# A change to a kernel

A Trainium2 kernel in raw Bass. Each change is traced through the code before it is run; then its result is given, and at the end why.

## The inputs

From the reference program:

~~~python
D_MODEL = 1024
BATCH = 1
SEQ = 1024
DEPTH = 1
DEC_BATCH = 8
DEC_SEQ = 8
PAST_LEN = 8192
PAGE_SIZE = 128
RW_HEAD = 64
RW_HEADS = D_MODEL // 128
RW_DIM = RW_HEADS * RW_HEAD
RW_DECAY_LORA = 64
RW_A_LORA = 64
RW_GATE_LORA = 128
RW_LN_EPS = 64e-5
RW_COLS = 3 * RW_DIM + RW_DECAY_LORA + RW_A_LORA + RW_GATE_LORA
SSM_DIM = D_MODEL
SSM_HEAD = 64
SSM_HEADS = SSM_DIM // SSM_HEAD
SSM_GROUPS = 2
SSM_STATE = 128
SSM_CONV = 4
SSM_CHUNK = 128
SSM_CONV_DIM = SSM_DIM + 2 * SSM_GROUPS * SSM_STATE
SSM_COLS = SSM_DIM + SSM_CONV_DIM + SSM_HEADS
GATE_COLS = 2 * D_MODEL
IN_COLS = RW_COLS + SSM_COLS + GATE_COLS
PEER_HEADS = 8
PEER_NKEYS = 128
PEER_EXPERTS = PEER_NKEYS * PEER_NKEYS
PEER_TOPK = 16
PEER_DKEY = 256
PEER_BLOCK = 128
NORM_EPS = 1e-6
kernel_name = 'rwkv7_mamba2_peer_hybrid_step'
~~~

The reference program's inputs, by name, type and shape:

~~~text
x_prompt: float32 [1, 1024, 1024]
x_sample: float32 [8, 8, 1024]
c_prompt: float32 [1, 1024]
c_sample: float32 [8, 1024]
state_shift: float32 [1, 8, 1024]
state_wkv: float32 [1, 8, 8, 64, 64]
state_conv: float32 [1, 8, 3, 1536]
state_ssm: float32 [1, 8, 16, 64, 128]
w_ada: float32 [1, 1024, 6144]
b_ada: float32 [1, 6144]
norm1_g: float32 [1, 1024]
w_in: float32 [1, 1024, 6416]
rw_mu: float32 [1, 1792]
rw_w0: float32 [1, 512]
rw_w2: float32 [1, 64, 512]
rw_a0: float32 [1, 512]
rw_a2: float32 [1, 64, 512]
rw_g2: float32 [1, 128, 512]
rw_k_k: float32 [1, 512]
rw_k_a: float32 [1, 512]
rw_r_k: float32 [1, 8, 64]
rw_ln_w: float32 [1, 512]
rw_ln_b: float32 [1, 512]
ssm_conv_w: float32 [1, 4, 1536]
ssm_conv_b: float32 [1, 1536]
ssm_dt_bias: float32 [1, 16]
ssm_A_log: float32 [1, 16]
ssm_D: float32 [1, 16]
ssm_norm_w: float32 [1, 1024]
w_pa: float32 [1, 512, 1024]
w_pb: float32 [1, 1024, 1024]
w_out: float32 [1, 1024, 1024]
norm2_g: float32 [1, 1024]
peer_wq: float32 [1, 1024, 2048]
peer_keys: float32 [1, 8, 2, 128, 128]
peer_u: float32 [1, 16384, 1024]
peer_v: float32 [1, 16384, 1024]
final_g: float32 [1024]
w_ada_f: float32 [1024, 2048]
b_ada_f: float32 [2048]
~~~

## The kernel

This version passes the check below. Parts that the changes do not touch are left out, as marked.

~~~python
from contextlib import ExitStack
import numpy as np
import concourse.bass as bass
from concourse import mybir
F32 = mybir.dt.float32
F32R = mybir.dt.float32r
I32 = mybir.dt.int32
U32 = mybir.dt.uint32
ALU = mybir.AluOpType
ACT = mybir.ActivationFunctionType
AX = mybir.AxisListType
P = 128
D = 1024
KC = D // P
SEQ = 1024
NSEQ, DSEQ = 8, 8
T = SEQ + NSEQ * DSEQ
# ... lines 18 to 22 left out
NPAIR = RDIM // P
SH, SD, SG, SN = 16, 64, 2, 128
# ... lines 25 to 36 left out
PH, NK, TOPK = 8, 128, 16
# ... lines 38 to 58 left out
BANKED_AT = 224
TOK_CHUNKS_BANKED = ((0, 512 - BANKED_AT), (512 - BANKED_AT, 1024 - BANKED_AT), (1024 - BANKED_AT, T))
class Progress:
    def __init__(self, sem, *steps, lead=1):
        self.sem, self.steps, self.n, self.lead = sem, list(steps), len(steps), lead
# ... lines 64 to 69 left out
    def done(self, step, rounds=0):
        return rounds * self.n + self.steps.index(step) + 1
# ... lines 72 to 89 left out
class Core:
    def __init__(self, nc, ctx, io):
        self.nc, self.ctx, self.io, self.sems, self.old = nc, ctx, io, [], []
    def sem(self, name):
        self.sems.append(self.nc.alloc_semaphore(name=name))
        return self.sems[-1]
# ... lines 96 to 101 left out
    def twin(self, name, shape, at=None):
        if at is None:
            at = self.nc.sbuf_base - 4 * int(np.prod(shape[1:]))
        return self.nc.alloc_sbuf_tensor_at(name, shape, dtype=F32R, offset=at)
    def lasting(self, name, shape, dt=F32):
        return self.ctx.enter_context(self.nc.sbuf_tensor(name, shape, dt))
ADA_FIRST = 16
ADA_STEP = (64 - ADA_FIRST) // NCH
def scale_gain(k, at, g, tiles=slice(0, 8)):
# ... lines 111 to 114 left out
def phase_start(k, pj, low_at):
    nc, io = k.nc, k.io
    NSMP = NSEQ * DSEQ
    xh, xl = pj.xh, pj.xl
    with ExitStack() as ctx:
        sb = lambda n, s, dt=F32: ctx.enter_context(nc.sbuf_tensor(n, s, dt))
# ... lines 121 to 126 left out
        sq = nc.alloc_sbuf_tensor_at("norm1_sq", [P, 4, T], dtype=F32, offset=low_at)
# ... lines 128 to 135 left out
        s_w = [k.sem(f"ada_w{i}_loaded") for i in range(2)]
# ... lines 137 to 148 left out
        s_sq = k.sem("norm1_square_done")
        s_add = k.sem("norm1_square_added")
# ... lines 151 to 165 left out
        with nc.Block() as block:
# ... lines 167 to 319 left out
            def _(dve):
# ... lines 321 to 350 left out
                def low(kc):
# ... lines 352 to 409 left out
        self.whole, self.size, self.at = whole, size, 0
# ... lines 411 to 419 left out
class Projection:
# ... lines 421 to 423 left out
        sb = lambda n, s, dt=F32: ctx.enter_context(nc.sbuf_tensor(n, s, dt))
        self.w = [sb(f"in_w{i}", [P, KC, P]) for i in range(2)]
        self.wh, self.wl = ([sb(f"in_w_{n}{i}", [P, KC, P], F32R) for i in range(2)] for n in ("high", "low"))
# ... lines 427 to 429 left out
        self.s_w = [k.sem(f"in_w{i}_loaded") for i in range(2)]
# ... lines 431 to 445 left out
    def split(self, pool, raw, high, low, count):
        g = self.k.nc.gpsimd
        g.tensor_copy(high[:, :, :], raw[:, :, :]).then_inc(self.s_high, 1)
        pool.wait_ge(self.s_high, count + 1)
        g.tensor_tensor(low[:, :, :], raw[:, :, :], high[:, :, :].bitcast(F32), ALU.subtract).then_inc(self.s_low, 1)
# ... lines 451 to 455 left out
        for kc in blocks:
# ... lines 457 to 481 left out
    def pool_side(self, pool):
        io = self.k.io
        def split(t, parity, earlier):
            pool.wait_ge(self.s_w[parity], 16 * earlier + 16)
            pool.wait_ge(self.s_high, one)
            pool.reg_alu(one, one, 1, ALU.max)
            self.split(pool, self.w[parity], self.wh[parity], self.wl[parity], t)
# ... lines 489 to 508 left out
def phase_inputs(k, pj):
    nc, io = k.nc, k.io
    with ExitStack() as ctx:
# ... lines 512 to 522 left out
        dkeep, dtx, ex, sq, poly = (c_.take(SH, T) for n in range(5))
# ... lines 524 to 539 left out
        s_out = [k.sem(f"cv_out{i}_stored") for i in range(2)]
# ... lines 541 to 551 left out
        s_w = k.sem("rwp_weights_loaded")
# ... lines 553 to 555 left out
        PE = Progress(k.sem("rwp_pe"), "gate", "zw", "za", "norm", "bonus")
        AC = Progress(k.sem("rwp_act"), "gate", "sw", "a", "lam", "linv", "lprev", "ln", "rn")
        DV = Progress(k.sem("rwp_dve"), "sub", "mix", "kkr", "sq", "cs", "csx", "norm_floor", "am", "kp", "kk",
                      "b", "rk", "ends", "outs", "bonus")
# ... lines 560 to 564 left out
        with nc.Block() as block:
# ... lines 566 to 624 left out
            def _(pe):
# ... lines 626 to 630 left out
                def product(lhsT, rhs, step):
                    for a0, b0 in TOK_CHUNKS_BANKED:
                        mm = nc.tensor.matmul(pa[:, a0:b0], lhsT, rhs[:, a0:b0], start=True, stop=True)
                    mm.then_inc(*PE.inc(step))
# ... lines 635 to 649 left out
                            pe.wait_ge(DV.sem, DV.now("sq", r))
# ... lines 651 to 832 left out
                    v.tensor_tensor(rn, kk, kk, ALU.mult).then_inc(*DV.inc("sq"))
# ... lines 834 to 926 left out
        sb = lambda n, s: ctx.enter_context(k.nc.sbuf_tensor(f"{tag}_{n}{h}", s, F32))
# ... lines 928 to 931 left out
        self.tmp = other.tmp if other else sb("tmp", [P, NPAIR, 2, CL])
# ... lines 933 to 935 left out
    nc, PE, AC, DV, h = k.nc, b.PE, b.AC, b.DV, ch.h
# ... lines 937 to 952 left out
        mm = nc.tensor.matmul(four(BANK_M)[rows, p_, :], in5[rows, KA, p_, :], in5[rows, BT, p_, :], start=True, stop=True)
# ... lines 954 to 979 left out
    nc, PE, AC, h = k.nc, b.PE, b.AC, ch.h
# ... lines 981 to 989 left out
def rw_matrix_dve(k, b, ch, kind, levels, at):
    v, PE, DV, h = k.nc.vector, b.PE, b.DV, ch.h
# ... lines 992 to 1003 left out
    tmp = ch.tmp[:, :, :, :].rearrange("p a i t -> p a (i t)")
# ... lines 1005 to 1028 left out
        sb = lambda n, s: ctx.enter_context(k.nc.sbuf_tensor(f"{tag}_{n}", s, F32))
# ... lines 1030 to 1035 left out
        self.PE = Progress(k.sem(f"{tag}_pe"), *in_turn_steps(chunks, ["mt", "m", "tok"], [["mx"], ["xmx"]], levels), *each(after_pe))
        self.AC = Progress(k.sem(f"{tag}_act"), *in_turn_steps(chunks, ["tok"], [["mx"]], levels), *each(after_act))
        self.DV = Progress(k.sem(f"{tag}_dve"), *inverse_steps(chunks, levels), *each(after_dve))
# ... lines 1039 to 1041 left out
        after = lambda *steps: [f"{s}_0" for s in steps]
        self.PE = Progress(k.sem("rws_pe"), *in_turn_steps((0,), ["mt", "m", "tok"], [["mx"], ["xmx"]], levels),
                           *after("rhs", "u", "y", "s"))
        self.AC = Progress(k.sem("rws_act"), *in_turn_steps((0,), ["tok"], [["mx"]], levels), *after("u", "y"))
        self.DV = Progress(k.sem("rws_dve"), *inverse_steps((0,), levels),
                           *after("rhs", "umask", "s_add", "s"))
# ... lines 1048 to 1056 left out
        io = self.k.io
# ... lines 1058 to 1080 left out
def phase_rw_prompt(k, rws, ssd):
    nc, io = k.nc, k.io
    BANK_Y, BANK_S, BANK_MOD = 0, 1, 2
    with ExitStack() as ctx:
        b = RwBuffers(k, ctx, "rwc", LEVELS, (0, 1), [], [], [], sets=2)
        PE, AC, DV = b.PE, b.AC, b.DV
# ... lines 1087 to 1090 left out
        sb = lambda n, s: ctx.enter_context(nc.sbuf_tensor(f"rwc_{n}", s, F32))
# ... lines 1092 to 1116 left out
        s_out = k.sem("rws_stored")
# ... lines 1118 to 1126 left out
        with nc.Block() as block:
# ... lines 1128 to 1337 left out
            def _(dve):
# ... lines 1339 to 1373 left out
                def sample_state_part():
# ... lines 1375 to 1391 left out
                    def scale(p_):
                        dve.wait_ge(s_pair_add, p_ + 1)
                        v.tensor_tensor(St[:, :, p_, :], St[:, :, p_, :], bc(k.lam_end[:, p_, NCH:NCH + NSEQ].unsqueeze(2), [P, NSEQ, CL]),
                                        ALU.mult).then_inc(s_pair_end, 1)
# ... lines 1396 to 1408 left out
def phase_ssd_prompt(k, ssd, smp, ob, d, z, S, s_out):
    nc, io = k.nc, k.io
    with ExitStack() as ctx:
        sb = lambda n, s: ctx.enter_context(nc.sbuf_tensor(f"sp_{n}", s, F32))
# ... lines 1413 to 1435 left out
        with nc.Block() as block:
            @block.sync
            def _(sp):
# ... lines 1439 to 1448 left out
                sp.dma_start(io["ssm_out"][0], S[:, :, :].rearrange("p h m -> p (h m)")).then_inc(s_out, 16)
# ... lines 1450 to 1502 left out
            def _(act):
                a = nc.scalar
                for c in range(NSC):
# ... lines 1506 to 1521 left out
                    a.activation(w[h][:, :, :], w[h][:, :, :], ACT.Exp, scale=-1.0).then_inc(*AF.inc("dec"))
# ... lines 1523 to 1572 left out
        eng.dma_start(op, zp).then_inc(k.s_z[i // 4], 16)
        eng.dma_start(os, zs).then_inc(k.s_z[i // 4], 16)
class SsdSampleInput:
# ... lines 1576 to 1583 stand in the diff
        tiles = io["xbc"][:, :, SEQ:T].rearrange("a p t -> p a t")
        for g in range(SG):
            of_group = self.inx[:, 0:KC, :].rearrange("p (i g) t -> p g i t", g=SG)[:, g]
# ... lines 1587 to 1591 left out
class FirstMergeWeights:
    def __init__(self, k):
# ... lines 1594 to 1596 left out
        self.s_w = k.sem("mg_w0_loaded")
# ... lines 1598 to 1600 left out
def phase_ssd_samples_and_post(k, smp, oa, ob, d, z, mw, s_prompt):
    nc, io = k.nc, k.io
    L = NSEQ * DSEQ
    GT = KC // SG
# ... lines 1605 to 1612 left out
    with ExitStack() as ctx:
        sb = lambda n, s: ctx.enter_context(nc.sbuf_tensor(f"ss_{n}", s, F32))
# ... lines 1615 to 1624 left out
        sq = [sb(f"square{i}", [P, SEQ]) for i in range(2)]
# ... lines 1626 to 1647 left out
        s_y = [k.sem(f"ro_y{i}_loaded") for i in range(NPAIR)]
        s_csg = k.sem("ss_cs_group_loaded")
        s_S = k.sem("ss_state_loaded")
        s_out = k.sem("ss_state_stored")
# ... lines 1652 to 1654 left out
        s_add = k.sem("ss_state_added")
# ... lines 1656 to 1662 left out
        s_sq = k.sem("so_square_done")
# ... lines 1664 to 1671 left out
        PE = Progress(k.sem("ss_pe"), "col", "bc", "x", "y", "sums")
        AC = Progress(k.sem("ss_act"), "excs", "col", "btok", "dec", "ln", "rstd")
        DV = Progress(k.sem("ss_dve"), "cb", "x", "diff", "min", "end", "ce", "xd", "w", "dx", "skip", "rs", "nw")
# ... lines 1675 to 1680 left out
        with nc.Block() as block:
            @block.sync
            def _(sp):
# ... lines 1684 to 1705 left out
                for s0 in range(0, NSEQ, 2):
                    sp.wait_ge(s_add, 2 * (s0 + 2))
                    sp.dma_start(io["ssm_out"][1 + s0:3 + s0].rearrange("s n m -> n s m"),
                                 S[:, s0:s0 + 2, :, :].rearrange("p s h m -> p s (h m)")).then_inc(s_out, 16)
                sp.wait_ge(s_prompt, 16)
                sp.wait_ge(s_out, 16 * (NSEQ // 2))
# ... lines 1712 to 1850 left out
            def _(act):
# ... lines 1852 to 1872 left out
                def rstd(step, part):
                    at(LN, step)
                    a.activation(part, part, ACT.Exp, scale=-0.5).then_inc(*RS.inc(step))
                def masked_x(s):
                    if s >= 2:
                        act.wait_ge(s_sm, 2 * (s - 1))
                    a.activation(xm[s % 2][:, :, :], xd[:, :, :], ACT.Copy, scale=k.seq_rows[:, s:s + 1]).then_inc(s_xm, 1)
                def square(i):
# ... lines 1881 to 1886 left out
                    a.activation(sq[i % 2][:, :], ob[:, i, 0:SEQ], ACT.Square).then_inc(s_sq, 1)
# ... lines 1888 to 1939 left out
                a.activation(rss[:, :, :], sample_sums, ACT.Ln, scale=1.0 / (GT * P), bias=k.const[:, 0:1]).then_inc(*AC.inc("ln"))
                rstd("so1", rs[:, 3, 0:QP])
                at(AC, "ln")
                a.activation(rss[:, :, :], rss[:, :, :], ACT.Exp, scale=-0.5).then_inc(*AC.inc("rstd"))
# ... lines 1944 to 1947 left out
            def _(dve):
# ... lines 1949 to 1964 left out
                def gate_prompt(i):
                    dve.wait_ge(s_silu, i + 1)
                    v.tensor_tensor(ob[:, i, 0:SEQ], ob[:, i, 0:SEQ], z[:, i, 0:SEQ], ALU.mult).then_inc(s_gp, 1)
                def scale(g, tiles=range(GT)):
                    at(SPR, f"so{g}")
                    dve.wait_ge(s_sq, GT * g + GT)
                    for j in [GT * g + i for i in tiles]:
                        v.scalar_tensor_tensor(out=ob[:, j, 0:SEQ], in0=ob[:, j, 0:SEQ], scalar=nw[:, j:j + 1], in1=spread_prompt,
                                               op0=ALU.mult, op1=ALU.mult).then_inc(s_n, 1)
# ... lines 1974 to 1980 left out
                def add_state(s):
                    dve.wait_ge(s_dec, s + 1)
                    for g in range(SG):
                        sv = S[:, s, GH * g:GH * g + GH, :]
                        dve.wait_ge(s_sm, 2 * s + g + 1)
                        v.tensor_tensor(sv, sv, ps[:, g, :].rearrange("p (h m) -> p h m", h=GH), ALU.add).then_inc(s_add, 1)
# ... lines 1987 to 1992 left out
                v.tensor_tensor(w[:, :, :], csg[:, :, :], bc(col[:, 1, :].unsqueeze(2), [P, GH, L]), ALU.subtract).then_inc(*DV.inc("diff"))
# ... lines 1994 to 2032 left out
                scale(1, (2,))
                add_state(7)
                scale(1, (3,))
def phase_merge(k, oa, ob, x1, xa, rounded, rstd, mw):
    nc, io = k.nc, k.io
    oa_r, ob_r, x1_r, xa_r = rounded
    as_f = lambda ap: ap.bitcast(F32)
    with ExitStack() as ctx:
        sb = lambda n, s, dt=F32: ctx.enter_context(nc.sbuf_tensor(f"mg_{n}", s, dt))
        def both(n, s):
            return sb(n, s), k.twin(f"mg_{n}_rounded", s)
        merged, merged_r = both("merged", [P, KC, T])
# ... lines 2045 to 2047 left out
        wbh = [sb(f"wb_high{i}", [P, KC, P], F32R) for i in range(2)]
        ga, ga_r = zip(*[both(f"ga{i}", [P, T]) for i in range(2)])
        gb, gb_r = zip(*[both(f"gb{i}", [P, T]) for i in range(2)])
        eight = lambda ap: ap[:, 0:D].rearrange("p (a b) -> p a b", a=KC)
# ... lines 2052 to 2058 stand in the diff
        s_wo = [k.sem(f"mg_wo{i}_loaded") for i in range(4)]
        s_wh = k.sem("mg_w_high_made")
        s_wl = k.sem("mg_w_low_made")
        s_oh = k.sem("mg_mixer_high_made")
        s_ol = k.sem("mg_mixer_low_made")
        s_mh = k.sem("mg_merged_high_made")
        s_ml = k.sem("mg_merged_low_made")
        s_g = [k.sem(f"mg_gates{i}_loaded") for i in range(2)]
        s_x = [k.sem(f"mg_x{i}_loaded") for i in range(2)]
        s_xs = [k.sem(f"mg_x1_{m}_stored") for m in range(KC)]
        s_sq = k.sem("mg_square_done")
        s_add = k.sem("mg_square_added")
# ... lines 2071 to 2073 left out
        PE = Progress(k.sem("mg_pe"), "a", "b")
        AC = Progress(k.sem("mg_act"), "ga", "gb")
        DV = Progress(k.sem("mg_dve"), "a", "b", "sum")
        s_out = k.sem("mg_out_matmul")
# ... lines 2078 to 2082 left out
        with nc.Block() as block:
            @block.sync
            def _(sp):
# ... lines 2086 to 2090 left out
                for m in range(KC):
# ... lines 2092 to 2094 left out
                    if m:
                        mw.load(sp, m, wa[h], wb[h], s_w[h])
                    if m >= 2:
                        sp.wait_ge(DV.sem, DV.done("sum", m - 2))
# ... lines 2099 to 2108 left out
                sp.wait_ge(DV.sem, DV.done("sum", KC - 1))
                load_out(2)
                load_x(1)
                load_out(3)
                for m in range(KC):
# ... lines 2114 to 2119 stand in the diff
                def low(out, raw, high, number):
                    pool.wait_ge(s_wh, number)
                    nc.gpsimd.tensor_tensor(out, raw, as_f(high), ALU.subtract).then_inc(s_wl, 1)
                for m in range(KC):
                    low(wal[m % 2][:, :, :], wa[m % 2][:, :, :], wah[m % 2][:, :, :], 2 * m + 1)
                    low(wbl[m % 2][:, :, :], wb[m % 2][:, :, :], wbh[m % 2][:, :, :], 2 * m + 2)
                for m in range(KC):
# ... lines 2127 to 2132 stand in the diff
                        for i, (w, x) in enumerate(((wh, xh), (wh, xl), (wl, xh))):
                            for a, b in TOK_CHUNKS_BANKED:
                                mm = nc.tensor.matmul(out[:, a:b], w[:, kc, :], x[:, kc, a:b], start=kc == 0 and i == 0,
                                                      stop=kc == n - 1 and i == 2)
                    return mm
                def part(out, w, x, kc, start=False, stop=False):
                    for a, b in TOK_CHUNKS_BANKED:
                        mm = nc.tensor.matmul(out[:, a:b], w[:, kc, :], x[:, kc, a:b], start=start, stop=stop)
                    return mm
                def by_high(out, wh, wl, x, n, first, number):
                    pe.wait_ge(s_wh, number)
                    for kc in range(n):
                        pe.wait_ge(s_oh, first + kc + 1)
                        part(out, wh, x, kc, start=kc == 0)
                        if kc == 0:
                            pe.wait_ge(s_wl, number)
# ... lines 2149 to 2154 left out
                by_high(pf[0], wah[0][:, :, :], wal[0][:, :, :], xa_r[:, :, :], NPAIR, 0, 1)
                by_high(pf[1], wbh[0][:, :, :], wbl[0][:, :, :], x1_r[:, :, :], KC, NPAIR, 2)
                by_low(pf[0], wah[0][:, :, :], oa_r[:, :, :], NPAIR, 0).then_inc(*PE.inc("a"))
                by_low(pf[1], wbh[0][:, :, :], ob_r[:, :, :], KC, NPAIR).then_inc(*PE.inc("b"))
                for m in range(1, KC):
                    h = m % 2
                    pe.wait_ge(s_wl, 2 * m + 1)
                    pe.wait_ge(DV.sem, DV.done("a", m - 1))
                    product(pf[0], wah[h][:, :, :], wal[h][:, :, :], xa_r[:, :, :], oa_r[:, :, :], NPAIR,
                            lambda kc: None).then_inc(*PE.inc("a"))
                    pe.wait_ge(s_wl, 2 * m + 2)
                    pe.wait_ge(DV.sem, DV.done("b", m - 1))
                    product(pf[1], wbh[h][:, :, :], wbl[h][:, :, :], x1_r[:, :, :], ob_r[:, :, :], KC,
                            lambda kc: None).then_inc(*PE.inc("b"))
                for m in range(KC):
                    pe.wait_ge(s_wl, wo_number(m))
# ... lines 2171 to 2182 stand in the diff
                copy = lambda out, in_: nc.scalar.activation(out, in_, ACT.Copy)
                def high_a(m):
                    act.wait_ge(s_w[m % 2], 32 * (m // 2 + 1))
                    copy(wah[m % 2][:, :, :], wa[m % 2][:, :, :]).then_inc(s_wh, 1)
                def high_b(m):
                    act.wait_ge(s_w[m % 2], 32 * (m // 2 + 1))
                    copy(wbh[m % 2][:, :, :], wb[m % 2][:, :, :]).then_inc(s_wh, 1)
                def high_out(m):
                    act.wait_ge(s_wo[m % 4], 16 * (m // 4 + 1))
                    copy(woh[m % 4], wo[m % 4]).then_inc(s_wh, 1)
# ... lines 2193 to 2198 left out
                for p_ in range(NPAIR):
                    copy(xa_r[:, p_, :], oa[:, p_, :]).then_inc(s_oh, 1)
                high_b(0)
                for kc in range(KC):
                    copy(x1_r[:, kc, :], ob[:, kc, :]).then_inc(s_oh, 1)
# ... lines 2204 to 2206 left out
                for m in range(1, KC):
                    gates(m)
                    if m + 1 < KC:
# ... lines 2210 to 2219 stand in the diff
                    act.wait_ge(s_res, 3 * m + 3)
                    if m >= 2:
                        act.wait_ge(s_add, max(1, m - 2))
                    nc.scalar.activation(sq[m % 2], x1[:, m, :], ACT.Square).then_inc(s_sq, 1)
# ... lines 2224 to 2226 left out
                nc.scalar.activation(rstd[:, :], pf[0][:, 0:T], ACT.Ln, scale=1.0 / D, bias=k.const[:, 0:1]).then_inc(s_r, 1)
                act.wait_ge(s_r, 1)
                nc.scalar.activation(rstd[:, :], rstd[:, :], ACT.Exp, scale=-0.5).then_inc(s_r, 1)
            @block.vector
            def _(dve):
                v = nc.vector
                subtract = lambda out, in0, in1: v.tensor_tensor(out, in0, in1, ALU.subtract)
                for p_ in range(NPAIR):
                    dve.wait_ge(s_oh, p_ + 1)
                    subtract(oa_r[:, p_, :], oa[:, p_, :], as_f(xa_r[:, p_, :])).then_inc(s_ol, 1)
# ... lines 2237 to 2255 stand in the diff
                        dve.wait_ge(s_add, kc - 1)
                    v.tensor_tensor(total, sq[0] if kc == 1 else total, sq[kc % 2], ALU.add).then_inc(s_add, 1)
                def scale(m):
                    a = k.mod[:, SC2 + m, :]
                    smp = token_views(x1[:, m, :])[1]
                    dve.wait_ge(s_xs[m], 16)
                    dve.wait_ge(s_sq, m + 1)
# ... lines 2263 to 2276 stand in the diff
    v = k.nc.vector
    g = k.mod[:, gate_at, :]
    (xp, xs), (yp, ys), (_, ts) = token_views(x), token_views(y), token_views(tmp)
# ... lines 2280 to 2285 left out
GTILES = 4
TG = GTILES * P
TD = T - TG
# ... lines 2289 to 2291 left out
def phase_scores(k, early, x1, rstd, xg, xd, val, idx):
    nc, io = k.nc, k.io
    NQ = 2 * PH
    with ExitStack() as ctx:
        sb = lambda n, s: ctx.enter_context(nc.sbuf_tensor(f"sc_{n}", s, F32))
# ... lines 2297 to 2299 left out
        keys = sb("keys", [P, NQ, NK])
        psq = ctx.enter_context(nc.psum_tensor("sc_psq", [P, 3, 512], F32))
        pss = ctx.enter_context(nc.psum_tensor("sc_pss", [P, 3, 512], F32))
        early.banks(ctx, "sce", 2)
        half = TD // 2
# ... lines 2305 to 2311 stand in the diff
        s_q = k.sem("sc_query_matmul")
        s_s = k.sem("sc_score_matmul")
        s_qe = k.sem("sc_query_evac")
        s_se = k.sem("sc_score_evac")
        NR = Progress(k.sem("sc_x_scaled"), "scaled", "samples")
# ... lines 2317 to 2319 left out
        parts = (("gathered", xg, slice(0, TG), slice(0, TG)), ("dense", xd, slice(0, DP), slice(TG, SEQ)),
                 ("samples", xd, slice(DP, TD), slice(SEQ, T)))
        DV = Progress(k.sem("sc_dve"), "max1", "idx1", "rep1", "max2", "idx2")
# ... lines 2323 to 2334 stand in the diff
                early.load_next(sp, 0, 0)
                for g in range(SCORE_GROUPS):
                    if g + 1 < SCORE_GROUPS:
# ... lines 2338 to 2340 left out
            def _(pool):
                early.credit(None, None, pool)
                for g in range(SCORE_GROUPS + 1):
                    early.low(pool, g, g % early.RING)
            def score(pe, i):
                pe.wait_ge(s_k, 16)
# ... lines 2347 to 2355 left out
            def _(pe):
                def product(i, out, wt, low, kc, start=False, stop=False):
                    for c, (x, a, b) in enumerate(chunks):
                        mm = nc.tensor.matmul(out[:, c, 0:b - a], wt[part_of(i)][:, kc, :], x[low][:, kc, a:b],
                                              start=start, stop=stop)
                    return mm
                first_two = ((0, psq), (1, pss))
                def by_high(i, out, kc):
# ... lines 2364 to 2367 left out
                    if kc == 0:
                        pe.wait_ge(s_wl, i + 1)
# ... lines 2370 to 2382 left out
                for i in range(2, NQ):
                    pe.wait_ge(s_wl, i + 1)
# ... lines 2385 to 2399 left out
            def _(act):
# ... lines 2401 to 2408 left out
                def split(i):
                    act.wait_ge(s_w[i % 2], 16 * (i // 2 + 1))
                    if i >= 3:
                        act.wait_ge(s_q, i - 1)
                    nc.scalar.activation(wh[part_of(i)][:, :, :], w[i % 2][:, :, :], ACT.Copy).then_inc(s_wh, 1)
                def high(kc):
                    b = k.mod[:, SH2 + kc, 0:1]
                    act.wait_ge(NR.sem, NR.done("scaled", kc))
                    for name, x, to, of in parts[0:2]:
                        nc.scalar.activation(x[0][:, kc, to], x1[:, kc, of], ACT.Identity, bias=b).then_inc(*NH.inc(name))
                    act.wait_ge(NR.sem, NR.done("samples", kc))
                    name, x, to, of = parts[2]
                    nc.scalar.activation(x[0][:, kc, to], x1[:, kc, of], ACT.Copy).then_inc(*NH.inc(name))
                early.credit(act, None, None)
                def evac(i):
                    out = pss if i == 1 else psq
                    act.wait_ge(s_q, i + 1)
                    if i >= 2:
# ... lines 2427 to 2437 stand in the diff
                evac(1)
                split(3)
                for i in range(2, NQ):
# ... lines 2441 to 2443 left out
                    if i + 2 < NQ:
                        split(i + 2)
                    else:
                        early.high(act, i + 2 - NQ, i + 2 - NQ, 0)
                    scores(i - 1)
                scores(NQ - 1)
                early.high(act, 2, 2, 0)
                early.gelu(act, 0, 0, 0)
                early.high(act, 3, 3, 0)
                early.gelu(act, 1, 1, 0)
                early.high(act, 4, 0, 1)
# ... lines 2455 to 2457 left out
            def _(dve):
                v = nc.vector
                tiles = [(j, slice(0, LAST if j == NTILE - 1 else P)) for j in range(NTILE)]
                def split(i):
                    dve.wait_ge(s_wh, i + 1)
                    at = part_of(i)
                    v.tensor_tensor(wl[at][:, :, :], w[i % 2][:, :, :], wh[at][:, :, :].bitcast(F32), ALU.subtract).then_inc(s_wl, 1)
                def scaled(kc):
                    b = k.mod[:, SH2 + kc, :]
                    smp = token_views(x1[:, kc, :])[1]
                    v.tensor_tensor(x1[:, kc, :], x1[:, kc, :], rstd[:, :], ALU.mult).then_inc(*NR.inc("scaled"))
                    dve.wait_ge(NR.sem, NR.done("scaled", kc))
                    v.tensor_tensor(smp, smp, bc(b[:, 1:NCOND].unsqueeze(2), [P, NSEQ, DSEQ]), ALU.add).then_inc(*NR.inc("samples"))
                def low(kc):
                    b = k.mod[:, SH2 + kc, 0:1]
                    for name, x, to, of in parts:
                        dve.wait_ge(NH.sem, NH.done(name, kc))
                        high = x[0][:, kc, to].bitcast(F32)
                        if name == "samples":
                            op = v.tensor_tensor(x[1][:, kc, to], x1[:, kc, of], high, ALU.subtract)
                        else:
                            op = v.scalar_tensor_tensor(out=x[1][:, kc, to], in0=x1[:, kc, of], scalar=b, in1=high,
# ... lines 2480 to 2490 stand in the diff
                    if kc == KC - 2:
                        split(2)
                for i in range(NQ):
                    s_, top, rest = sc[i % 2], slice(0, 8), slice(8, 16)
                    def done(step):
                        dve.wait_ge(DV.sem, DV.done(step, i))
                    if i + 3 < NQ:
                        split(i + 3)
# ... lines 2499 to 2532 left out
def group_products(nc, out, wh, wl, x, a, b):
    passes = [(w, half, kc) for kc in range(KC) for w, half in ((wh, x[0]), (wh, x[1]), (wl, x[0]))]
    for n, (w, half, kc) in enumerate(passes):
        yield nc.tensor.matmul(out[:, 0:b - a], w[:, kc, :], half[:, kc, a:b], start=n == 0, stop=n == len(passes) - 1)
class EarlyGroups:
# ... lines 2538 to 2540 left out
    def __init__(self, k, count):
        self.k, self.count = k, count
        self.s_u = [k.sem(f"eg_u{i}_loaded") for i in range(2)]
        self.s_st = [k.sem(f"eg_act{i}_stored") for i in range(2)]
        self.PU = Progress(k.sem("eg_u_products"), "all")
        self.GE = Progress(k.sem("eg_gelu"), "all", lead=self.RING)
        self.UH = Progress(k.sem("eg_u_high"), "all")
        self.UL = Progress(k.sem("eg_u_low"), "all")
    def shared_buffers(self, ctx):
        sb = lambda n, dt=F32: ctx.enter_context(self.k.nc.sbuf_tensor(f"eg_{n}", [P, KC, P], dt))
        self.u = [sb(f"u{i}") for i in range(2)]
        self.uh = [sb(f"u_high{i}", F32R) for i in range(2)]
        self.ul = [sb(f"u_low{i}", F32R) for i in range(2)]
    def buffers(self, ctx, x):
        self.x = x
        sb = lambda n, s, dt=F32: ctx.enter_context(self.k.nc.sbuf_tensor(f"eg_{n}", s, dt))
        for i in range(2, EARLY_PARTS):
# ... lines 2558 to 2579 left out
    def store(self, sp, g, par):
# ... lines 2581 to 2583 left out
        sp.dma_start(row[:, ROW_V + D:ROW], self.out[par % 2][:, ROW_V:TG]).then_inc(self.s_st[par % 2], 16)
# ... lines 2585 to 2599 left out
    def high(self, act, g, par, number):
        if self.exists(g):
            act.wait_ge(self.s_u[par % 2], 16 * self.pair(par, number) + 16)
            self.k.nc.scalar.activation(self.uh[self.part(g, par)][:, :, :], self.u[par % 2][:, :, :], ACT.Copy).then_inc(*self.UH.inc("all"))
    def low(self, pool, g, par):
        if self.exists(g):
            pool.wait_ge(self.UH.sem, self.UH.now("all", g))
            at = self.part(g, par)
            self.k.nc.gpsimd.tensor_tensor(self.ul[at][:, :, :], self.u[par % 2][:, :, :], self.uh[at][:, :, :].bitcast(F32),
                                           ALU.subtract).then_inc(*self.UL.inc("all"))
# ... lines 2610 to 2612 left out
        at = self.part(g, par)
        for mm in group_products(self.k.nc, self.ps[par], self.uh[at], self.ul[at], self.x, 0, TG):
# ... lines 2615 to 2627 left out
def phase_topk(k, early, val, idx, selT, where, gates):
    nc = k.nc
    NQ, K2 = 2 * PH, TOPK * TOPK
    HK = PH * TOPK
    with ExitStack() as ctx:
        sb = lambda n, s, dt=F32: ctx.enter_context(nc.sbuf_tensor(f"tk_{n}", s, dt))
# ... lines 2634 to 2637 left out
        ab = sb("ab", [P, 2, HK], U32)
# ... lines 2639 to 2646 left out
        over = ctx.enter_context(nc.psum_tensor("tk_over", [P, 512], F32))
# ... lines 2648 to 2651 left out
        PE = Progress(k.sem("tk_pe"), "turned")
        common = ("idf", "cand", "cmax1", "cidx1", "crep1", "cmax2", "cidx2", "shift", "abf", "off",
                  "eq0", "pick0", "e0", "eq1", "pick1", "e1")
        DG = Progress(k.sem("tk_dve_gathered"), *common, "flat", "where", "sum", "rec", "gate")
        DD = Progress(k.sem("tk_dve_dense"), *common, "sum", "rec", "gate")
        early.banks(ctx, "tke")
        def select(v, j, jj, slot, n, DV, done, done_before):
# ... lines 2659 to 2663 left out
            v.tensor_tensor(cand[r, :, :].rearrange("p h (a b) -> p h a b", a=TOPK),
                            bc(vv[:, :, 0, :].unsqueeze(3), [n, PH, TOPK, TOPK]),
                            bc(vv[:, :, 1, :].unsqueeze(2), [n, PH, TOPK, TOPK]), ALU.add).then_inc(*DV.inc("cand"))
# ... lines 2667 to 2687 left out
            pf = pos[r, :, :].rearrange("p h a -> p (h a)")
            v.tensor_scalar(ab[r, 0, :], pf, 4, None, ALU.logical_shift_right)
            v.tensor_scalar(ab[r, 1, :], pf, TOPK - 1, None, ALU.bitwise_and).then_inc(*DV.inc("shift"))
            done(DV, "shift")
            v.tensor_copy(abf[r, :, :], ab[r, :, :]).then_inc(*DV.inc("abf"))
            v.tensor_tensor(prob[r, :, :], best[r, :, :], bc(best[r, :, 0:1], [n, PH, TOPK]), ALU.subtract).then_inc(*DV.inc("off"))
# ... lines 2694 to 2699 left out
            for side in range(2):
                v.tensor_tensor(eq[r, :, :], bc(abf[r, side, :].unsqueeze(2), [n, HK, TOPK]),
                                bc(iota_ps[r, :].unsqueeze(1), [n, HK, TOPK]), ALU.is_equal).then_inc(*DV.inc(f"eq{side}"))
# ... lines 2703 to 2718 left out
            v.tensor_reduce(ssum[r, :], prob[r, :, :], AX.X, ALU.add).then_inc(*DV.inc("sum"))
# ... lines 2720 to 2723 left out
            v.tensor_tensor(gate.rearrange("p (h a) -> p h a", h=PH), prob[r, :, :],
                            bc(ssum[r, :].unsqueeze(2), [n, PH, TOPK]), ALU.mult).then_inc(*DV.inc("gate"))
# ... lines 2726 to 2804 left out
                    def done(S_, step):
                        dve.wait_ge(S_.sem, S_.now(step, j if S_ is EX else jj))
                        dve.reg_alu(three, three, 3, ALU.max)
# ... lines 2808 to 2814 left out
def phase_spread(k, early, selT):
    nc, io = k.nc, k.io
# ... lines 2817 to 2826 left out
    with ExitStack() as ctx:
        sb = lambda n, s, dt=F32: ctx.enter_context(nc.sbuf_tensor(f"wt_{n}", s, dt))
# ... lines 2829 to 2848 left out
        PE = Progress(k.sem("wt_matmul"), *batches)
# ... lines 2850 to 2865 left out
        with nc.Block() as block:
# ... lines 2867 to 2906 left out
            def _(dve):
                v = nc.vector
                OH.credit(dve)
                def split(n, lo, hi):
                    dve.wait_ge(s_high, n)
                    w = selT[:, LOW, lo:hi]
                    v.tensor_tensor(w, w, selT[:, HIGH, lo:hi], ALU.subtract).then_inc(s_low, 1)
# ... lines 2914 to 3009 left out
def phase_experts_and_final(k, first, x, where, gates, acc, acc_tok):
    nc, io = k.nc, k.io
    with ExitStack() as ctx:
        sb = lambda n, s, dt=F32: ctx.enter_context(nc.sbuf_tensor(f"ex_{n}", s, dt))
        u, uh, ul = first.u, first.uh, first.ul
        vt = k.v_first
        vh, vl = ([[sb(f"v_{n}{s}{i}", [P, D], F32R) for i in range(2)] for s in range(2)] for n in ("high", "low"))
# ... lines 3017 to 3020 left out
        wh, wl = ([[sb(f"w_{n}{s}{i}", [P, TD], F32R) for i in range(2)] for s in range(2)] for n in ("high", "low"))
# ... lines 3022 to 3054 left out
        def over(n, shape, at):
            return nc.alloc_sbuf_tensor_at(f"fin_{n}", [P] + shape, dtype=F32, offset=at), at + 4 * int(np.prod(shape))
        xf, at = over("x", [KC, T], rows_at)
        pick, at = over("pick", [COL_TILES, P], at)
        rs, at = over("rstd", [2, QD], at)
        assert at <= rows_end, (at, rows_end)
        sq, at = over("square", [KC, TD], k.squares_at)
# ... lines 3062 to 3091 left out
        with nc.Block() as block:
# ... lines 3093 to 3240 left out
            def _(act):
                copy = lambda out, in_: nc.scalar.activation(out, in_, ACT.Copy)
# ... lines 3243 to 3290 left out
                def closing(vg):
# ... lines 3292 to 3298 left out
                    for m in range(KC):
                        at(FD, f"res_d{m}")
                        nc.scalar.activation(sq[:, m, 0:dense], xf[:, m, TG:SEQ], ACT.Square).then_inc(*FA.inc(f"square_d{m}"))
                    at(FD, "res_s")
                    nc.scalar.activation(sq[:, :, dense:TD], xf[:, :, SEQ:T], ACT.Square).then_inc(*FA.inc("square_s"))
# ... lines 3304 to 3316 left out
            def _(dve):
                v = nc.vector
                subtract = lambda out, in0, in1: v.tensor_tensor(out, in0, in1, ALU.subtract)
                def u_low(r, s):
                    dve.wait_ge(UH.sem, UH.now(f"u{s}", r))
                    subtract(ul[s][:, :, :], u[s][:, :, :], as_f32(uh[s][:, :, :])).then_inc(*UL.inc(f"u{s}"))
                def v_low(r, par, s):
                    dve.wait_ge(VH.sem, VH.now(f"v{s}", r))
                    subtract(vl[s][par][:, :], vt[s][:, :], as_f32(vh[s][par][:, :])).then_inc(*VL.inc(f"v{s}"))
# ... lines 3326 to 3329 left out
                def w_low(r, par, s):
                    dve.wait_ge(WH.sem, WH.now(f"w{s}", r))
                    subtract(wl[s][par][:, :], w[s][:, :], as_f32(wh[s][par][:, :])).then_inc(*WL.inc(f"w{s}"))
# ... lines 3333 to 3340 left out
                def slot_weight(r, par, i):
# ... lines 3342 to 3346 left out
                    v.tensor_tensor_reduce(out=rows[i][:, at:at + P], in0=rows[i][:, at:at + P], in1=k.ident[:, :],
                                           scale=gate[par][:, t, j:j + 1], scalar=0.0, op0=ALU.mult, op1=ALU.add,
                                           accum_out=wsp[:, i:i + 1]).then_inc(*WS.inc(f"x{i}"))
                def slot(r, par, i):
# ... lines 3351 to 3353 left out
                    dve.wait_ge(SX.sem, SX.back(i, GTILES, r))
# ... lines 3355 to 3421 left out
                def scale_samples():
                    at(FD, "res_s")
                    at(FP, "spread_d")
                    v.tensor_tensor(x_smp, x_smp, bc(spread_ps["d"][:, dense:TD].unsqueeze(1), [P, KC, T - SEQ]), ALU.mult).then_inc(*FD.inc("norm_s"))
# ... lines 3426 to 3461 left out
def program(nc, io):
    with ExitStack() as ctx:
        k = Core(nc, ctx, io)
        for name, shape in (("proj", (PROJ_TILES + 1, P, TX)), ("rwc", (NCH + 1, P, 5, NPAIR, CL)),
# ... lines 3466 to 3468 left out
            io[name] = nc.dram_tensor(name, shape, F32, kind="Internal").ap()
        k.copied = NK - COPY_CHUNK * NCH
        k.par = k.lasting("par", [P, NPAR])
        k.mod = k.lasting("mod", [P, 64, NCOND])
        k.ident = k.lasting("ident", [P, P])
        k.ones = k.lasting("ones", [P, P])
# ... lines 3475 to 3480 stand in the diff
            k.cT = k.lasting("cT", [P, KC, COL_TILE])
            k.fold = k.lasting("fold", [P, COL_TILE])
            k.lam_end = k.lasting("lam_end", [P, NPAIR, NCH + NSEQ])
# ... lines 3484 to 3495 left out
            with nc.sbuf_tensor("xe_high", [P, KC, TXE], F32R) as xh, nc.sbuf_tensor("xe_low", [P, KC, TXE], F32R) as xl, \
                    ExitStack() as pj_ctx:
                low_at = nc.sbuf_base - 4 * KC * TXE
# ... lines 3499 to 3505 left out
            k.s_z = [k.sem(f"ssd_z{i}_loaded") for i in range(2)]
            k.s_rw_in = [k.sem(f"ro_in{i}_loaded") for i in range(2)]
# ... lines 3508 to 3512 left out
            oa, oa_r = k.lasting("oa", [P, NPAIR, T]), k.twin("oa_rounded", [P, NPAIR, T])
            ob, ob_r = k.lasting("ob", [P, KC, T]), k.twin("ob_rounded", [P, KC, T])
            mw, smp = FirstMergeWeights(k), SsdSampleInput(k)
            with nc.sbuf_tensor("ssd_z", [P, KC, T], F32) as z, nc.sbuf_tensor("sp_state", [P, SH, SD], F32) as S:
                s_prompt = k.sem("sp_state_stored")
                with first_ctx, ssd_ctx:
# ... lines 3519 to 3524 stand in the diff
            with nc.sbuf_tensor("mg_oa_high", [P, NPAIR, T], F32, side="right") as xa:
                xa_r = k.twin("mg_oa_high_rounded", [P, NPAIR, T], nc.sbuf_top)
                phase_merge(k, oa, ob, x1, xa, (oa_r, ob_r, x1_r, xa_r), rstd, mw)
        early_ctx = ExitStack()
        with ExitStack() as mixer:
            sb = lambda n, shape, dt=F32: mixer.enter_context(nc.sbuf_tensor(n, shape, dt))
            xd = [sb(f"x_dense_{n}", [P, KC, TD], F32R) for n in ("high", "low")]
            where = sb("where", [P, GTILES, PH * TOPK], U32)
# ... lines 3533 to 3538 stand in the diff
            k.s_v_first = [k.sem(f"ex_v{s}_loaded") for s in range(2)]
            with nc.sbuf_tensor("x_gathered_high", [P, KC, TG], F32R) as xgh, \
                    nc.sbuf_tensor("x_gathered_low", [P, KC, TG], F32R) as xgl:
                xg = [xgh, xgl]
                with nc.sbuf_tensor("selT", [P, 4, TD], F32) as selT:
                    early.buffers(early_ctx, xg)
                    with nc.sbuf_tensor("val", [P, NTILE, 2 * PH, TOPK], F32) as val, \
                            nc.sbuf_tensor("idx", [P, NTILE, 2 * PH, TOPK], U32) as idx:
# ... lines 3547 to 3552 left out
            acc = sb("acc", [P, KC, TD])
            acc_tok = sb("acc_tok", [P, GTILES, D])
# ... lines 3555 to 3614 left out
    arrays, io = {}, {}
    for name, a in _arrays(inputs).items():
        arrays["in_" + name] = a
        io[name] = nc.dram_tensor("in_" + name, a.shape, _mybir.dt.from_np(a.dtype), kind="ExternalInput").ap()
    for name, shape in _OUTS.items():
        io[name] = nc.dram_tensor("out_" + name, shape, F32, kind="ExternalOutput").ap()
# ... lines 3621 to 3633 left out
~~~

## The check

Each version is built for the chip and then run in the instruction-level simulator with its race detector on. The run must end, and the outputs must be finite and agree with the reference within bounds. A version can fail by a data race, a semaphore race, a deadlock, NaN or inf, wrong values, a read of memory that it has not written, or a refusal by the build. The simulator fills memory that was never written with NaN and refuses most reads of bytes that still belong to an earlier tile.

## Change 1, to the kernel above

~~~diff
--- before.py
+++ after.py
@@ -1576,8 +1576,10 @@
     def __init__(self, k):
         L = NSEQ * DSEQ
         self.k = k
+        k.sample_input_at = k.nc.sbuf_base
         self.inx, self.rows = k.lasting("ss_in", [P, NXBC, L]), k.lasting("ss_rows", [SH, 3, L])
         self.csb = k.lasting("ss_cs_all", [P, SH, L])
+        k.sample_input_end = k.nc.sbuf_base
         self.s_in = k.sem("ss_in_loaded")
     def load(self, eng):
         io = self.k.io
@@ -2052,7 +2054,13 @@
         wo = [wb[0][:, :, :], wb[1][:, :, :], eight(ga[0]), eight(gb[0])]
         woh = [wbh[0][:, :, :], wbh[1][:, :, :], eight(ga_r[1]), eight(gb_r[1])]
         wol = [wbl[0][:, :, :], wbl[1][:, :, :], eight(ga_r[0]), eight(gb_r[0])]
-        sq, total, tmp = [oa[:, i, :] for i in range(2)], oa[:, 2, :], oa[:, 3, :]
+        sq = [ob[:, i, :] for i in range(2)]
+        over = lambda n, shape, at: nc.alloc_sbuf_tensor_at(f"mg_{n}", shape, dtype=F32, offset=at)
+        total = over("total", [P, T], k.sample_input_at)[:, :]
+        tmp = over("tmp", [P, T], k.sample_input_end - 4 * T)[:, :]
+        assert k.sample_input_end - 4 * (T - SEQ) >= k.sample_input_at + 4 * T
+        wq = [over(f"wq{i}", [P, KC, P], k.w_q_at + 4 * D * i) for i in range(2)]
+        merged_high = [xa_r[:, i, :] for i in range(NPAIR)] + [oa_r[:, i, :] for i in range(KC - NPAIR)]
         ps = [ctx.enter_context(nc.psum_tensor(f"mg_ps{i}", [P, 3, 512], F32)) for i in range(2)]
         pf = [banked(p_) for p_ in ps]
         s_w = [mw.s_w, k.sem("mg_w1_loaded")]
@@ -2114,6 +2122,9 @@
                     if m + 4 < KC:
                         sp.wait_ge(s_out, m + 1)
                         load_out(m + 4)
+                    elif m < KC - 2:
+                        i = m + 4 - KC
+                        sp.dma_start(wq[i][:, :, :], io["w_q"][i]).then_inc(k.s_wq[i], 16)
                     store(sp, m)
             @block.gpsimd
             def _(pool):
@@ -2127,6 +2138,17 @@
                     low(wol[m % 4], wo[m % 4], woh[m % 4], wo_number(m))
             @block.tensor
             def _(pe):
+                def out_product(m):
+                    out = pf[m % 2]
+                    for kc in range(KC):
+                        if m == 0:
+                            pe.wait_ge(s_ml, kc + 1)
+                        high, low = merged_high[kc], merged_r[:, kc, :]
+                        for i, (w, x) in enumerate(((woh, high), (woh, low), (wol, high))):
+                            for a, b in TOK_CHUNKS_BANKED:
+                                mm = nc.tensor.matmul(out[:, a:b], w[m % 4][:, kc, :], x[:, a:b], start=kc == 0 and i == 0,
+                                                      stop=kc == KC - 1 and i == 2)
+                    return mm
                 def product(out, wh, wl, xh, xl, n, ready):
                     for kc in range(n):
                         ready(kc)
@@ -2171,12 +2193,14 @@
                     if m >= 2:
                         pe.wait_ge(s_res, 3 * (m - 1))
                     else:
-                        pe.wait_ge(DV.sem, DV.done("sum", KC - 1))
-                    product(pf[m % 2], woh[m % 4], wol[m % 4], ob_r[:, :, :], merged_r[:, :, :], KC,
-                            lambda kc: pe.wait_ge(s_ml, kc + 1) if m == 0 else None).then_inc(s_out, 1)
-                pe.wait_ge(s_add, KC - 1)
+                        pe.wait_ge(DV.sem, DV.done("ab"[m], KC - 1))
+                    out_product(m).then_inc(s_out, 1)
+                pe.wait_ge(s_add, KC - 2)
                 for a, b in TOK_CHUNKS_BANKED:
-                    mm = nc.tensor.matmul(pf[0][:, a:b], k.ones[:, :], total[:, a:b], start=True, stop=True)
+                    nc.tensor.matmul(pf[0][:, a:b], k.ones[:, :], total[:, a:b], start=True, stop=False)
+                pe.wait_ge(s_sq, KC)
+                for a, b in TOK_CHUNKS_BANKED:
+                    mm = nc.tensor.matmul(pf[0][:, a:b], k.ones[:, :], sq[(KC - 1) % 2][:, a:b], start=False, stop=True)
                 mm.then_inc(s_sum, 1)
             @block.scalar
             def _(act):
@@ -2210,10 +2234,10 @@
                         high_a(m + 1)
                         high_b(m + 1)
                 high_out(0)
-                act.wait_ge(PE.sem, PE.done("b", KC - 1))
+                act.wait_ge(PE.sem, PE.done("a", KC - 1))
                 for kc in range(KC):
                     act.wait_ge(DV.sem, DV.done("sum", kc))
-                    copy(ob_r[:, kc, :], merged[:, kc, :]).then_inc(s_mh, 1)
+                    copy(merged_high[kc], merged[:, kc, :]).then_inc(s_mh, 1)
                 for m in range(1, 4):
                     high_out(m)
                 for m in range(KC):
@@ -2237,19 +2261,23 @@
                 for kc in range(KC):
                     dve.wait_ge(s_oh, NPAIR + kc + 1)
                     subtract(ob_r[:, kc, :], ob[:, kc, :], as_f(x1_r[:, kc, :])).then_inc(s_ol, 1)
+                def merged_low(kc):
+                    dve.wait_ge(s_mh, kc + 1)
+                    subtract(merged_r[:, kc, :], merged[:, kc, :], as_f(merged_high[kc])).then_inc(s_ml, 1)
                 for m in range(KC):
                     h = m % 2
                     dve.wait_ge(AC.sem, AC.done("ga", m))
                     dve.wait_ge(PE.sem, PE.done("a", m))
                     v.tensor_tensor(ga[h][:, :], pf[0][:, 0:T], ga[h][:, :], ALU.mult).then_inc(*DV.inc("a"))
+                    if m == KC - 1:
+                        for kc in range(KC - 1):
+                            merged_low(kc)
                     dve.wait_ge(AC.sem, AC.done("gb", m))
                     dve.wait_ge(PE.sem, PE.done("b", m))
                     v.tensor_tensor(gb[h][:, :], pf[1][:, 0:T], gb[h][:, :], ALU.mult).then_inc(*DV.inc("b"))
                     dve.wait_ge(DV.sem, DV.done("b", m))
                     v.tensor_tensor(merged[:, m, :], ga[h][:, :], gb[h][:, :], ALU.add).then_inc(*DV.inc("sum"))
-                for kc in range(KC):
-                    dve.wait_ge(s_mh, kc + 1)
-                    subtract(merged_r[:, kc, :], merged[:, kc, :], as_f(ob_r[:, kc, :])).then_inc(s_ml, 1)
+                merged_low(KC - 1)
                 def add_square(kc):
                     dve.wait_ge(s_sq, kc + 1)
                     if kc >= 2:
@@ -2263,14 +2291,13 @@
                     v.tensor_scalar(x1[:, m, 0:SEQ], x1[:, m, 0:SEQ], a[:, 0:1], None, ALU.mult).then_inc(s_a, 1)
                     v.tensor_tensor(smp, smp, bc(a[:, 1:NCOND].unsqueeze(2), [P, NSEQ, DSEQ]), ALU.mult).then_inc(s_a, 1)
                 for m in range(KC):
+                    if m >= 2:
+                        add_square(m - 1)
                     dve.wait_ge(s_out, m + 1)
                     dve.wait_ge(s_x[m // 4], 16)
                     add_gated(k, dve, x1[:, m, :], pf[m % 2][:, 0:T], tmp, GT1 + m, s_res, 3 * m)
-                    if m >= 2:
-                        add_square(m - 1)
-                        if m < KC - 1:
-                            scale(m - 2)
-                add_square(KC - 1)
+                    if 2 <= m < KC - 1:
+                        scale(m - 2)
                 for m in range(KC - 3, KC):
                     scale(m)
 def add_gated(k, dve, x, y, tmp, gate_at, sem, base):
@@ -2305,7 +2332,7 @@
         part_of = lambda i: 2 if i == 2 else i % 2
         assert EARLY_PARTS == 3
         chunks = ((xg, 0, TG), (xd, 0, half), (xd, half, TD))
-        s_w = [k.sem(f"sc_w{i}_loaded") for i in range(2)]
+        s_w = k.s_wq
         s_wh = k.sem("sc_w_high_made")
         s_wl = k.sem("sc_w_low_made")
         s_k = k.sem("sc_keys_loaded")
@@ -2323,12 +2350,10 @@
         with nc.Block() as block:
             @block.sync
             def _(sp):
-                for i in range(NQ):
-                    if i >= 2:
-                        sp.wait_ge(s_wl, i - 1)
+                sp.dma_start(keys[:, :, :], io["keysT"]).then_inc(s_k, 16)
+                for i in range(2, NQ):
+                    sp.wait_ge(s_wl, i - 1)
                     sp.dma_start(w[i % 2][:, :, :], io["w_q"][i]).then_inc(s_w[i % 2], 16)
-                    if i == 1:
-                        sp.dma_start(keys[:, :, :], io["keysT"]).then_inc(s_k, 16)
                 for g in range(2):
                     sp.wait_ge(s_wl, NQ - 1 + g)
                     early.load(sp, g, g)
@@ -2427,11 +2452,10 @@
                         act.wait_ge(s_s, i - 1)
                     nc.scalar.activation(q[i % 2][:, 0:TG + half], flat(out[:, :, :])[:, 0:TG + half], ACT.Copy)
                     nc.scalar.activation(q[i % 2][:, TG + half:T], out[:, 2, 0:half], ACT.Copy).then_inc(s_qe, 1)
+                split(0)
                 high(0)
-                split(0)
-                high(1)
                 split(1)
-                for kc in range(2, KC):
+                for kc in range(1, KC):
                     high(kc)
                 split(2)
                 evac(0)
@@ -2480,11 +2504,10 @@
                                                         op0=ALU.add, op1=ALU.subtract)
                         op.then_inc(*NL.inc(name))
                 scaled(0)
+                split(0)
                 scaled(1)
-                split(0)
-                scaled(2)
                 split(1)
-                for kc in range(3, KC):
+                for kc in range(2, KC):
                     scaled(kc)
                 for kc in range(KC):
                     low(kc)
@@ -3475,6 +3498,7 @@
         k.const = k.lasting("const", [P, 4])
         k.shift_sb = k.lasting("shift_sb", [P, KC, NSEQ])
         until_scores = ExitStack()
+        scores_at = nc.sbuf_base
         with ExitStack() as until_merge:
             k.ctx = until_merge
             k.pairones = k.lasting("pairones", [P, P])
@@ -3519,6 +3543,8 @@
                     phase_ssd_prompt(k, ssd, smp, ob, d, z, S, s_prompt)
                 k.retire(k.s_d, *k.s_z, *k.s_rw_in, mw.s_w, smp.s_in, s_prompt)
                 phase_ssd_samples_and_post(k, smp, oa, ob, d, z, mw, s_prompt)
+            k.w_q_at = scores_at + 4 * (2 * KC * TD + 2 * GTILES * PH * TOPK)
+            k.s_wq = [k.sem(f"sc_w{i}_loaded") for i in range(2)]
             x1 = until_scores.enter_context(nc.sbuf_tensor("x1_sb", [P, KC, T], F32, side="right"))
             x1_r = k.twin("x1_rounded", [P, KC, T], nc.sbuf_top)
             rstd = until_scores.enter_context(nc.sbuf_tensor("norm2_rstd", [P, T], F32, side="right"))
@@ -3533,6 +3559,7 @@
             gates = sb("gates", [P, GTILES, PH * TOPK])
             early = EarlyGroups(k, NK)
             k.squares_at = nc.sbuf_base
+            assert k.squares_at == k.w_q_at
             early.shared_buffers(mixer)
             k.v_first_at = nc.sbuf_base + 4 * (KC * TD + GTILES * D + 8 * D + 2 * NTB * TB)
             k.v_first = [nc.alloc_sbuf_tensor_at(f"ex_v{s}", [P, D], dtype=F32, offset=k.v_first_at + 4 * D * s) for s in range(2)]
~~~

### Trace

1. The hunks, in order.
 - SsdSampleInput: records `sample_input_at` and `sample_input_end` around `inx`, `rows`, `csb`.
 - Merge buffers: `sq` goes to `ob` rows 0 and 1; `total`, `tmp` go over the sample input; `wq[0..1]` sit at `w_q_at`; `merged_high` is `xa_r` rows plus `oa_r` rows.
 - Merge SP: two w_q loads on `k.s_wq`.
 - Merge PE: `out_product`, new waits on DV "a"/"b", and a split final sum in `pf[0]`.
 - Merge ACT: waits for PE "a", writes `merged_high`.
 - Merge DVE: `merged_low` moves forward, `add_square` is reordered, the last one is removed.
 - Scores: `s_w = k.s_wq`, SP loads start at i=2, ACT and DVE splits move.
 - Program: `scores_at`, `w_q_at`, `s_wq`, an equality assert.

2. `total` and `tmp`. NXBC is 1536/128 = 12 by the reference's SSM_CONV_DIM; L = 64. Bytes: `inx` 3072, `rows` 768, `csb` 4096, in all 7936. `total` is bytes 0..4352; `tmp` is 3584..7936. Do they collide? `add_gated` takes `(_, ts) = token_views(tmp)`, so only columns 1024..1088 are touched: 7680..7936. The assert demands 7680 >= 4352, true. The sample input belongs to the earlier phase, and `k.lasting` keeps its range until the merge ends. `total` is written first by the kc=1 add, from `sq[0]` and `sq[1]`, before any read of it.

3. `merged_high`. NPAIR = 512/128 = 4, so rows are 4 + 4 = 8. Both are F32R twins, and ACT writes them through those handles. Are the old contents still needed? `xa_r` and `oa_r` feed only the "a" products, apart from DVE's subtractions that read `xa_r` to make `oa_r`. ACT waits `PE.done("a", KC - 1)` = 7*2+1 = 15, the last "a" matmul; matmuls complete in program order. `oa` is no longer `sq`, `total` or `tmp`, so nothing else writes `oa_r` later. Closed.

4. Early `merged_low`: can it block? At m=7 DVE finishes "a", then waits `s_mh` 1..7. ACT needs `high_out(0)`, PE "a" at 15 and sums 0..6. PE "a" 7 waits `DV.done("a", 6)` and weights, none behind the new block. Sums 0..6 were made earlier. ACT's copy 7 waits for sum 7, but DVE asks for only 7 copies before it. `high_out(0)` waits `s_wo[0]`; its load's gate is left out. The printed `DV.done("sum", KC - 1)` wait precedes `load_out(2)`, and the load of 0 lies before it or in unseen lines. Those lines are unchanged, so the residual doubt is only whether some wait there needs DVE's last "b". The buffer wb[0] is last used by m=6, which needs no such wait. Then "b", sum, `merged_low(7)` follow; no cycle in the printed lines.

5. Output products. m=0 writes `pf[0]` after `DV.done("a", 7)` = 22, after DVE's last gate read of it; m=1 writes `pf[1]` after done("b", 7) = 23. Meanwhile DVE reads `pf[1]`: the two tensors are separate three-bank allocations, so no bank is shared. Each kc waits `s_ml` kc+1, and DVE had waited `s_mh` kc+1 before that increment, so both halves exist. For m=2 the wait is `s_res` 3; for m=7, 18, which covers the add_gated of m=5. `x[:, a:b]` is 2-D on each row, as `high` and `low` are; all operands are F32R. The stationary waits on `s_wl` by `wo_number(m)` remain.

6. Squares. `sq` in `ob`: is `ob_r` still read? ACT's first Square waits `s_res` 3, which follows PE "b" of m=7, its last reader. Recycling: square m=2 waits `s_add` 1, when add 1 has consumed both slots; m=4 waits 2; m=7 waits 5, when add 5 has consumed sq[1]. DVE at m=2 does add_square(1) needing `s_sq` 2, which needs `s_res` 6, already issued. At m=7 add_square(6) needs `s_sq` 7 and that needs `s_res` 21 and `s_add` 4. No cycle. Scales run 0..4 in the loop and 5..7 after, each behind `s_sq`.

7. Final sum. `s_add` reaches 6 after adds 1..6, covering squares 0..6; the second pass adds `sq[1]`, square 7, after `s_sq` 8. The chunks end at 288, 800, 1088, which with the 224 offset lie at 512, 1024, 1312: three banks. The PSUM page of the Trainium skill says the first matmul clears bits over its whole bank; here each start has its own bank, so the second pass accumulates. Does the first pass overwrite `pf[0]` before m=6 is read? Add 6 waits square 6, hence `s_res` 21, hence the gated read of m=6. Closed.

8. w_q prefetch. SP issues at m=4 and m=5, i=0 and 1, behind `DV.done("sum", KC - 1)`. TD = 576, so `w_q_at` is scores_at + 4*(9216 + 1024) = +40960, to +49152. `oa` takes 17408 bytes and `ob` 34816 after X bytes of earlier constants, so `sq` ends at X + 26112. The prefetch misses it when X <= 14848. Printed constants are small (`pairones` 512, `lam_end` 384 if NCH is 16), but others are left out, so X cannot be totalled. Since X + 52224 exceeds 49152, the sample input and the merge buffers lie above wq in any case. The old `ob` readers are complete by sum 7.

9. Who reads those bytes? The assert ties `w_q_at` to the base where `early.shared_buffers` places `u0`, then `u1` 4096 later, matching `4 * D * i`. The two xd halves, `where` and `gates` are 18432*2 + 2048*2 = 40960, so it holds; `x1` and `rstd` are on the right side. That scores' `w` is `early.u` is in left-out lines, but `assert EARLY_PARTS == 3` and the `early.load` gating on `s_wl` fit it.

10. Semaphores and scores order. `s_wq` gets one 16 each in merge; i=0 and 1 wait 16, i=2 waits 32 and its load waits `s_wl` 1. So two loads on one semaphore are never in flight together. ACT split(0) waits DMA only; DVE does scaled(0), then split(0) needs `s_wh` 1. ACT high(0) needs scaled and samples 0, issued before it; split(1) follows, and DVE reaches its own split(1) after scaled(1). No circle. Any clearing of semaphores between phases is in left-out lines; `mw.s_w` likewise crosses a phase boundary.

11. Weighing. No printed line breaks. The riskiest access is the w_q DMA over dead `ob`, closed by `sp.wait_ge(DV.sem, DV.done("sum", KC - 1))`, subject to the unseen X leaving `sq` clear. The forecast is a pass.

Verdict before the run: it passes the check (chance of passing: 84 in 100).

### Result

The version read memory that it had not written, or went out of bounds.

~~~text
RuntimeError: Attempt to read data for sbuf tensor eg_u0 (id: 175) accessed memory that's potentially conflicting with
  - mg_wq0_11418 (line 2058, 
~~~

## Trying a fix

The message, cut after `line 2058,`, refuses a read made as `eg_u0` (id 175) because its bytes belong to `mg_wq0_11418`. Merge's SP loads `w_q` blocks 0 and 1 through the `wq` handles at `k.w_q_at`. `shared_buffers` then makes separate tensors `u0` and `u1` on those bytes. Scores now loads only from i=2, so the first `split(0)` reads `eg_u0` without any write under that name. Equal addresses do not carry ownership across; the change's `wq = [over(...)]` line set this off. Block 1 has the same slip in `u1`. A repair must give the prefetch and every later user one handle, as `k.v_first` does. Doing it in `shared_buffers` covers scores, the early groups and the experts; the `sb` calls still reserve the space.

~~~diff
--- before.py
+++ after.py
@@ -2060,5 +2060,5 @@
         tmp = over("tmp", [P, T], k.sample_input_end - 4 * T)[:, :]
         assert k.sample_input_end - 4 * (T - SEQ) >= k.sample_input_at + 4 * T
-        wq = [over(f"wq{i}", [P, KC, P], k.w_q_at + 4 * D * i) for i in range(2)]
+        wq = k.wq = [over(f"wq{i}", [P, KC, P], k.w_q_at + 4 * D * i) for i in range(2)]
         merged_high = [xa_r[:, i, :] for i in range(NPAIR)] + [oa_r[:, i, :] for i in range(KC - NPAIR)]
         ps = [ctx.enter_context(nc.psum_tensor(f"mg_ps{i}", [P, 3, 512], F32)) for i in range(2)]
@@ -2572,5 +2572,6 @@
     def shared_buffers(self, ctx):
         sb = lambda n, dt=F32: ctx.enter_context(self.k.nc.sbuf_tensor(f"eg_{n}", [P, KC, P], dt))
-        self.u = [sb(f"u{i}") for i in range(2)]
+        reserved = [sb(f"u{i}") for i in range(2)]
+        self.u = self.k.wq
         self.uh = [sb(f"u_high{i}", F32R) for i in range(2)]
         self.ul = [sb(f"u_low{i}", F32R) for i in range(2)]
~~~

Both blocks are then written and read through the same two tensors, and later loads into `early.u` use them too. Layout is unchanged: `u0` and `u1` still hold 8192 bytes, and the handles have the same shape, type and addresses. The run had already got through merge to a scores read, so the wait on `s_wq[0]` before that read was met. The remaining risk is a later fault in the reordered scores code, or a left-out use of the old tensors. Chance of passing: 85 in 100.

The patched version passed the check.

The run confirms the cause: with one pair of tensors for load and read, the refusal is gone; the patched version was not run on a chip. The patch only quiets the check. It moves no byte, adds no wait and gives up none of the prefetch. That `split(0)` reads `early.u`, and that `first` in the experts is this object, rests on left-out lines, though the try states both plainly. The try's "every later user" asks for more than the rule does: only the reads of the two prefetched blocks have to go through the tensors of their load.

## Why change 1 failed

The rule comes from the check's text: most reads of bytes that still belong to an earlier tile are refused. Before the change, scores loaded its own parts 0 and 1, so the load and the read could share a tensor.

A chip would not be harmed. `split` waits `16 * (i // 2 + 1)` on the semaphore that the DMA raises, and the Trainium skill's DMA page says that the full 16 means all data landed.

The trace in hindsight. Step 9 went wrong. It asked "Who reads those bytes?", found that the assert puts `u0` on `w_q_at`, and took equal addresses as an answer.

The printed code showed otherwise. `wq` was a local name in `phase_merge` and was not stored on `k`, while `self.u` came from a fresh `sbuf_tensor`. `k.v_first`, which `phase_experts_and_final` takes as `vt`, showed how one tensor is handed across phases.

Step 11 then said "No printed line breaks", which was false. It named the right transfer, the w_q DMA, though the refused access is the later read, and closed it on `DV.done("sum", KC - 1)`. That orders the write after the old readers of `ob`; it says nothing about the later read.

The counts that decide steps 2, 4, 5 and 8 hold on recount: 7936 bytes, 15, 22 and 23, and 40960. The patched version passed with the merge's reordering as it stood, so the run showed no second fault there.

To carry over. When a change prefetches data into a later phase's buffer by laying a tensor over its address, check that the later read uses the same tensor object as the load. An address assert and a completed semaphore do not satisfy this simulator's check.
